# A change to a kernel

A Trainium2 kernel in Tile for eight cores. Each change is traced through the code before it is run; then its result is given, and at the end why.

## The inputs

From the reference program:

~~~python
D_MODEL = 1024
BATCH = 1
SEQ = 512
DEPTH = 2
N_MIXERS = 2
DN_HEADS = 8
DN_HEAD_DIM = 128
DN_INNER = DN_HEADS * DN_HEAD_DIM
DN_CONV = 4
DN_CHUNK = 64
DN_IN_COLS = 4 * DN_INNER + 2 * DN_HEADS
CV_WIDTH = 31
MEM_LEN = 256
XA_HEADS = 4
XA_HEAD_DIM = D_MODEL // XA_HEADS
D_FF = 4 * D_MODEL
N_DN_LAYERS = (DEPTH + 1) // 2
N_CV_LAYERS = DEPTH // 2
RMS_EPS = 1e-6
LN_EPS = 1e-5
kernel_name = "hybrid_deltanet_conformer_xattn_trunk"
~~~

The reference program's inputs, by name, type and shape, before any split over the cores:

~~~text
x: bfloat16 [1, 512, 1024]
mem: bfloat16 [1, 256, 1024]
dn_norm: bfloat16 [1, 1024]
dn_w_in: bfloat16 [1, 1024, 4112]
dn_w_conv: bfloat16 [1, 4, 3072]
dn_a_log: bfloat16 [1, 8]
dn_dt_bias: bfloat16 [1, 8]
dn_out_norm: bfloat16 [1, 128]
dn_w_out: bfloat16 [1, 1024, 1024]
cv_norm: bfloat16 [1, 1024]
cv_w_pw1: bfloat16 [1, 1024, 2048]
cv_b_pw1: bfloat16 [1, 2048]
cv_w_dw: bfloat16 [1, 31, 1024]
cv_b_dw: bfloat16 [1, 1024]
cv_ln_g: bfloat16 [1, 1024]
cv_ln_b: bfloat16 [1, 1024]
cv_w_pw2: bfloat16 [1, 1024, 1024]
cv_b_pw2: bfloat16 [1, 1024]
xa_norm: bfloat16 [2, 1024]
xa_mem_norm: bfloat16 [2, 1024]
xa_w_q: bfloat16 [2, 1024, 1024]
xa_w_kv: bfloat16 [2, 1024, 2048]
xa_w_o: bfloat16 [2, 1024, 1024]
mlp_norm: bfloat16 [2, 1024]
mlp_w_up: bfloat16 [2, 1024, 4096]
mlp_w_down: bfloat16 [2, 4096, 1024]
final_norm: bfloat16 [1024]
~~~

## The kernel

This version passes the check below.

~~~python
from concourse import bass, mybir
F16 = mybir.dt.float16
BF = mybir.dt.bfloat16
F32 = mybir.dt.float32
AF = mybir.ActivationFunctionType
OP = mybir.AluOpType
AX = mybir.AxisListType
GROUPS = [list(range(8))]
C8 = ("core_a", "core_b", "hbm")
P = 128
def input_shard_spec():
    return {
        "dn_a_log": (None, C8),
        "dn_dt_bias": (None, C8),
        "dn_w_out": (None, None, C8),
        "cv_norm": (None, C8),
        "cv_w_dw": (None, None, C8),
        "cv_b_dw": (None, C8),
        "cv_ln_g": (None, C8),
        "cv_ln_b": (None, C8),
        "cv_w_pw2": (None, None, C8),
        "cv_b_pw2": (None, C8),
        "xa_w_o": (None, None, C8),
        "mlp_norm": (None, C8),
        "mlp_w_up": (None, None, C8),
        "mlp_w_down": (None, C8, None),
        "final_norm": (C8,),
    }
def kernel(tc, ins, outs):
    nc = tc.nc
    out = outs[0]
    V, G, T = nc.vector, nc.gpsimd, nc.tensor
    class Act:
        def __init__(self):
            self.load, self.seen = None, []
        def _dep(self, a, b):
            tc.add_manual_dep(a.ins, b.ins.name, mybir.DependencyInfo(mybir.DependencyClass.NoSync, mybir.DependencyReason.DATA), reason="table order")
        def preload(self, name):
            i = nc.scalar.preload_act_table_set(name)
            for s in self.seen:
                self._dep(i, s)
            self.load, self.seen = i, []
        def activation(self, *a, **k):
            i = nc.scalar.activation(*a, **k)
            if a[2] in (AF.Ln, AF.Exp, AF.Silu, AF.Tanh):
                self._dep(i, self.load)
                self.seen.append(i)
            return i
        def copy(self, *a, **k):
            return nc.scalar.copy(*a, **k)
    A = Act()
    A.preload("natural_log_exp_and_others")
    pid = nc.partition_id()
    head = pid // 2
    MM = 0.131
    XCH = 3.0
    import contextlib
    es = contextlib.ExitStack()
    with es:
        W = es.enter_context(tc.sbuf_pool(name="W", bufs=1))
        R = es.enter_context(tc.sbuf_pool(name="R", bufs=2))
        R1 = es.enter_context(tc.sbuf_pool(name="R1", bufs=1))
        X = es.enter_context(tc.sbuf_pool(name="X", bufs=1))
        TF = es.enter_context(tc.sbuf_pool(name="TF", bufs=12))
        TH = es.enter_context(tc.sbuf_pool(name="TH", bufs=4))
        PP = es.enter_context(tc.psum_pool(name="PP", bufs=8))
        EN = mybir.EngineType
        es.enter_context(tc.manual_schedule(engines={EN.SP}))
        KB = 1024
        def ps(shape=(P, 512), dt=F32):
            return PP.tile(list(shape), dt, name="ps")
        def tf():
            return TF.tile([P, 256], F32, name="tf")
        def th(dt):
            return TH.tile([P, 256], dt, name="th")
        def hxt(h):
            return R.tile([P, 2080], F16, name=f"hx{h}")
        def rx8(t):
            return t[:, 0:2048].rearrange("p (r f) -> p r f", r=8)
        def bc(ap, n):
            return ap.unsqueeze(1).broadcast_to([ap.shape[0], n, ap.shape[1]])
        def kp(ap):
            return ap.rearrange("(k p) f -> p k f", p=P)
        def w(shape, dt, name):
            return W.tile(shape, dt, name=name)
        d = w
        def sl(t):
            return slice(t * P, (t + 1) * P)
        HS = [slice(0, 256), slice(256, 512)]
        dma = nc.sync.dma_start
        xr = X.tile([P, 4, 1024], BF, name="xr", offset=0)
        xh = X.tile([P, 8, 512], F16, name="xh", offset=8 * KB)
        win = X.tile([P, 4, 8, P], BF, name="win", offset=16 * KB)
        memr = X.tile([P, 2, 1024], BF, name="memr", offset=24 * KB)
        rows = w([P, P], BF, "rows")
        rows2 = w([P, P], BF, "rows2")
        V.memset(rows[:], 0.0)
        V.memset(rows2[:], 0.0)
        rp = {}
        cnt = [0, 0]
        def row(which, name, ap, n):
            c = cnt[which]
            rp[name] = (which, c)
            dma(out=(rows, rows2)[which][c:c + n, :], in_=ap)
            cnt[which] += n
        def r128(ap):
            return ap.rearrange("l (k p) -> (l k) p", p=P)
        wba = w([P, 8, 2], BF, "wba")
        sc2 = w([P, 2], BF, "sc2")
        w_in = ins["dn_w_in"][0]
        def load_x(t):
            dma(out=xr[:, t, :], in_=ins["x"][0, t * P:(t + 1) * P, :])
        def load_in(j):
            dma(out=win[:, j], in_=kp(w_in[:, bass.ds(pid * P + 1024 * j, P)]))
        load_x(0)
        row(0, "dng", r128(ins["dn_norm"][:, :]), 8)
        load_x(1)
        for j in (1, 0):
            row(0, f"conv{j}", ins["dn_w_conv"][0, :, bass.ds(pid * P + 1024 * j, P)], 4)
        load_in(1)
        row(0, "conv2", ins["dn_w_conv"][0, :, bass.ds(pid * P + 2048, P)], 4)
        for j in range(2):
            dma(out=wba[:, :, j:j + 1], in_=kp(w_in[:, bass.ds(pid + 4096 + 8 * j, 1)]))
        load_x(2)
        dma(out=sc2[:, 0:1], in_=ins["dn_dt_bias"][0:1, 0:1].broadcast_to([P, 1]))
        load_x(3)
        dma(out=sc2[:, 1:2], in_=ins["dn_a_log"][0:1, 0:1].broadcast_to([P, 1]))
        load_in(2)
        row(1, "dno", ins["dn_out_norm"][:, :], 1)
        row(1, "xag", r128(ins["xa_norm"][:, :]), 16)
        row(1, "memg", r128(ins["xa_mem_norm"][:, :]), 16)
        load_in(0)
        row(1, "mlpg", ins["mlp_norm"][:, :], 2)
        row(1, "cvg", ins["cv_norm"][:, :], 1)
        row(1, "b1a", ins["cv_b_pw1"][0:1, bass.ds(pid * P, P)], 1)
        load_in(3)
        row(1, "b1g", ins["cv_b_pw1"][0:1, bass.ds(pid * P + 1024, P)], 1)
        row(1, "dw", ins["cv_w_dw"][0], 31)
        row(1, "bdw", ins["cv_b_dw"][:, :], 1)
        dma(out=memr[:], in_=ins["mem"][0].rearrange("(t p) f -> p t f", p=P))
        row(1, "lng", ins["cv_ln_g"][:, :], 1)
        row(1, "lnb", ins["cv_ln_b"][:, :], 1)
        row(1, "b2", ins["cv_b_pw2"][:, :], 1)
        wkv, wq, wo, wup, wdn = {}, {}, {}, {}, {}
        def load_xa(l):
            wkv[l] = w([P, 2, 8, 256], BF, "wkv")
            for j in range(2):
                dma(out=wkv[l][:, j], in_=kp(ins["xa_w_kv"][l][:, bass.ds(head * 256 + 1024 * j, 256)]))
                if j == 0:
                    wq[l] = w([P, 8, 256], BF, "wq")
                    dma(out=wq[l][:], in_=kp(ins["xa_w_q"][l][:, bass.ds(head * 256, 256)]))
        def load_o(l, **at):
            wo[l] = (X if at else W).tile([P, 8, P], BF, name=f"wo{l}", **at)
            dma(out=wo[l][:], in_=kp(ins["xa_w_o"][l]))
        def load_mlp(l, *at):
            wup[l] = X.tile([P, 8, 512], BF, name=f"wup{l}", offset=at[0]) if at else w([P, 8, 512], BF, f"wup{l}")
            dma(out=wup[l][:], in_=kp(ins["mlp_w_up"][l]))
            wdn[l] = X.tile([P, 4, 1024], BF, name=f"wdn{l}", offset=at[1]) if at else w([P, 4, 1024], BF, f"wdn{l}")
            dma(out=wdn[l][:], in_=kp(ins["mlp_w_down"][l]))
        load_xa(0)
        xc = w([P, 4, P], BF, "xc")
        dma(out=xc[:], in_=ins["x"][0, :, bass.ds(pid * P, P)].rearrange("(t p) f -> p t f", p=P))
        wout = w([P, 8, P], BF, "wout")
        dma(out=wout[:], in_=kp(ins["dn_w_out"][0]))
        load_o(0)
        load_mlp(0)
        fnb = w([P, P], BF, "fnb")
        dma(out=fnb[:], in_=ins["final_norm"][:].unsqueeze(0).broadcast_to([P, P]))
        def blockdiag(tile, b):
            G.memset(tile[:], 1.0)
            n = P // b
            t3 = tile[:].rearrange("p (n b) -> p n b", b=b)
            G.affine_select(out=t3, in_=t3, pattern=[[-b, n], [0, b]], compare_op=OP.is_ge, fill=0.0, base=0, channel_multiplier=1)
            G.affine_select(out=t3, in_=t3, pattern=[[b, n], [0, b]], compare_op=OP.is_ge, fill=0.0, base=b - 1, channel_multiplier=-1)
        idb = w([P, P], BF, "idb")
        G.memset(idb[:], 1.0)
        G.affine_select(out=idb[:], in_=idb[:], pattern=[[-1, P]], compare_op=OP.is_equal, fill=0.0, base=0, channel_multiplier=1)
        id16 = w([P, P], F16, "id16")
        V.tensor_copy(out=id16[:], in_=idb[:])
        idf = w([P, P], F32, "idf")
        V.tensor_copy(out=idf[:], in_=idb[:])
        onesb = w([P, P], BF, "onesb")
        V.memset(onesb[:], 1.0)
        onesf = w([P, P], F32, "onesf")
        V.memset(onesf[:], 1.0)
        onesk = w([8, P], F32, "onesk")
        V.memset(onesk[:], 1.0 / 1024)
        cst = w([P, 4], F32, "cst")
        V.memset(cst[:, 0:1], 1e-6)
        V.memset(cst[:, 1:2], 1e-5)
        V.memset(cst[:, 2:3], -2.772588722239781)
        V.memset(cst[:, 3:4], -0.5 * 4.852030263919617)
        e6, e5, ln16, qsc = (cst[:, i:i + 1] for i in range(4))
        triu = d([P, P], F32, "triu")
        G.memset(triu[:], 1.0)
        G.affine_select(out=triu[:], in_=triu[:], pattern=[[1, P]], compare_op=OP.is_ge, fill=0.0, base=0, channel_multiplier=-1)
        madd = d([P, P], F32, "madd")
        G.memset(madd[:], 0.0)
        G.affine_select(out=madd[:], in_=madd[:], pattern=[[1, P]], compare_op=OP.is_ge, fill=-1e30, base=0, channel_multiplier=-1)
        lvl = {}
        prev = id16
        for b in (2, 4, 8, 16, 32, 64, 128):
            bd = d([P, P], F16, f"bd{b}")
            if b < 128:
                blockdiag(bd, b)
            else:
                G.memset(bd[:], 1.0)
            m = d([P, P], F16, f"lv{b}")
            G.tensor_tensor(out=m[:], in0=bd[:], in1=prev[:], op=OP.subtract)
            lvl[b // 2] = m
            prev = bd
        upad = w([P, 32 + 512], F16, "upad")
        V.memset(upad[:, 0:32], 0.0)
        pre = [d([P, 516], F16, f"pre{j}") for j in range(3)]
        for j in range(3):
            V.memset(pre[j][:, 0:4], 0.0)
        vpar = nc.vector.partition_id() % 2
        ppar = nc.tensor.partition_id() % 2
        prms = []
        def params(rw_):
            pt = ps((P, P), BF)
            T.transpose(pt[:, :], rw_[:, :], idb[:])
            prm = w([P, P], F32, f"prm{len(prms)}")
            V.tensor_copy(out=prm[:], in_=pt[:])
            prms.append(prm)
        def col(name, i=0, n=1):
            which, c = rp[name]
            return prms[which][:, c + i:c + i + n]
        scf = w([P, 2], F32, "scf")
        nal = d([P, 1], F32, "nal")
        hres = w([P, 512], F32, "hres")
        cdiag = d([P, 12, P], BF, "cdiag")
        ddiag = w([P, 31, P], BF, "ddiag")
        dn = [{}, {}]
        def t2(h, dt, name):
            dn[h][name] = d([P, 256], dt, f"{name}{h}")
            return dn[h][name]
        def v2(ap):
            return ap[:].rearrange("p (t f) -> p t f", f=P)
        def xpart(h):
            ssx = d([P, 2], F32, f"ssx{h}")
            for i in range(2):
                t = 2 * h + i
                pk = ps((P, 1024), BF)
                for k in range(8):
                    T.transpose(pk[:, sl(k)], xr[:, t, sl(k)], idb[:])
                if t == 0:
                    params(rows)
                jk = R1.tile([P, 8, 256], F16, name="part0")
                if t != 1:
                    A.activation(jk[:, 0:4, :], xr[:, t, :].rearrange("p (a b) -> p a b", a=4), AF.Square, accum_out=ssx[:, i:i + 1])
                else:
                    V.scalar_tensor_tensor(out=jk[:, 0:4, :], in0=xr[:, t, :].rearrange("p (a b) -> p a b", a=4), scalar=1.0, in1=xr[:, t, :].rearrange("p (a b) -> p a b", a=4), op0=OP.mult, op1=OP.mult, accum_out=ssx[:, i:i + 1])
                V.tensor_tensor(out=xh[:, 0:5, sl(t)], in0=pk[:, 0:640].rearrange("p (k f) -> p k f", f=P), in1=col("dng", 0, 5).unsqueeze(2).broadcast_to([P, 5, P]), op=OP.mult)
                for k in range(5, 8):
                    A.activation(xh[:, k, sl(t)], pk[:, sl(k)], AF.Copy, scale=col("dng", k))
                yield 0.7, 0.8
            psx = ps((P, 256))
            for i in range(2):
                T.matmul(psx[:, sl(i)], lhsT=ssx[:, i:i + 1].broadcast_to([P, P]), rhs=idf[:], start=True, stop=True)
            rx = t2(h, F32, "rx")
            A.activation(rx[:], psx[:], AF.Ln, bias=e6, scale=1.0 / 1024)
            A.activation(rx[:], rx[:], AF.Exp, scale=-0.5)
            rxc = d([P, 2], F32, f"rxc{h}")
            A.activation(rxc[:], ssx[:], AF.Ln, bias=e6, scale=1.0 / 1024)
            A.activation(rxc[:], rxc[:], AF.Exp, scale=-0.5)
            dn[h]["rxc"] = rxc
            yield 0.5, 0.5, f"x{h}"
        def proj_in(h, j):
            pj = ps((P, 256))
            for k in range(8):
                T.matmul(pj[:], lhsT=win[:, j, k, :], rhs=xh[:, k, HS[h]], start=(k == 0), stop=(k == 7))
            return pj
        def conv_silu(h, j, nm, dt):
            pj = proj_in(h, j)
            if h == 0:
                for i in range(4):
                    V.tensor_scalar(out=cdiag[:, 4 * j + i, :], in0=idb[:], scalar1=col(f"conv{j}", i), scalar2=None, op0=OP.mult)
            V.tensor_tensor(out=pre[j][:, 4 + 256 * h:260 + 256 * h], in0=pj[:], in1=dn[h]["rx"][:], op=OP.mult)
            yield 8 * MM, 0.7
            pc = ps((P, 256))
            for i in range(4):
                T.matmul(pc[:], lhsT=cdiag[:, 4 * j + i, :], rhs=pre[j][:, 1 + i + 256 * h:257 + i + 256 * h], start=(i == 0), stop=(i == 3))
            yield 4 * MM, 0.2
            sg = tf()
            V.tensor_scalar(out=sg[:], in0=pc[:], scalar1=-40.0, scalar2=None, op0=OP.max)
            sigm(sg)
            o = dn[h][nm] = tf() if dt == F32 else t2(h, dt, nm)
            V.tensor_tensor(out=o[:], in0=pc[:], in1=sg[:], op=OP.mult)
            yield 0, 2.2
        def sigm(sg):
            A.activation(sg[:], sg[:], AF.Exp, scale=-1.0)
            A.activation(sg[:], sg[:], AF.Ln, bias=1.0)
            A.activation(sg[:], sg[:], AF.Exp, scale=-1.0)
        def l2(h, nm, bias, E):
            src = dn[h][nm]
            sq = th(BF)
            A.activation(sq[:], src[:], AF.Square)
            yield 0, 0.4
            p = ps((P, 256))
            T.matmul(p[:], lhsT=onesb[:], rhs=sq[:], start=True, stop=True)
            r = tf()
            A.activation(r[:], p[:], AF.Ln, bias=e6)
            if bias is None:
                A.activation(r[:], r[:], AF.Exp, scale=-0.5)
            else:
                A.activation(r[:], r[:], AF.Exp, scale=-0.5, bias=bias)
            n = t2(h, F16, nm + "n")
            E.tensor_tensor(out=n[:], in0=src[:], in1=r[:], op=OP.mult)
            yield MM, 1.3
        def gates(h):
            D_ = dn[h]
            yield f"x{h}"
            if h == 0:
                V.tensor_copy(out=scf[:], in_=sc2[:])
                A.activation(nal[:], scf[:, 1:2], AF.Exp)
            pab = ps((P, 2, 2))
            for i in range(2):
                for k in range(8):
                    T.matmul(pab[:, i, :], lhsT=xh[:, k, sl(2 * h + i)], rhs=wba[:, k, :], start=(k == 0), stop=(k == 7))
            ab = d([P, 2, 2], F32, f"ab{h}")
            V.tensor_tensor(out=ab[:], in0=pab[:], in1=D_["rxc"][:].unsqueeze(2).broadcast_to([P, 2, 2]), op=OP.mult)
            sp, sp2, g_, ncol = (d([P, 2], F32, f"{n}{h}") for n in ("sp", "sp2", "g_", "ncol"))
            beta = d([P, 2], F32, f"beta{h}")
            A.activation(sp[:], ab[:, :, 1], AF.Abs, bias=scf[:, 0:1])
            V.tensor_scalar(out=beta[:], in0=ab[:, :, 0], scalar1=-80.0, scalar2=None, op0=OP.max)
            A.activation(sp[:], sp[:], AF.Exp, scale=-1.0)
            A.activation(sp[:], sp[:], AF.Ln, bias=1.0)
            A.activation(beta[:], beta[:], AF.Exp, scale=-1.0)
            V.tensor_scalar(out=sp2[:], in0=ab[:, :, 1], scalar1=scf[:, 0:1], scalar2=0.0, op0=OP.add, op1=OP.max)
            V.tensor_tensor(out=sp[:], in0=sp[:], in1=sp2[:], op=OP.add)
            V.tensor_scalar(out=g_[:], in0=sp[:], scalar1=nal[:], scalar2=-1.0, op0=OP.mult, op1=OP.mult)
            V.tensor_scalar(out=beta[:], in0=beta[:], scalar1=1.0, scalar2=None, op0=OP.add)
            V.reciprocal(out=beta[:], in_=beta[:])
            yield 0.8, 2.0
            pgb = ps((P, 256))
            for i in range(2):
                T.matmul(pgb[:, sl(i)], lhsT=g_[:, i:i + 1].broadcast_to([P, P]), rhs=triu[:], start=True, stop=True)
            pgc = ps((P, 2))
            T.matmul(pgc[:], lhsT=triu[:], rhs=g_[:], start=True, stop=True)
            pbb = ps((P, 256))
            for i in range(2):
                T.matmul(pbb[:, sl(i)], lhsT=beta[:, i:i + 1].broadcast_to([P, P]), rhs=idf[:], start=True, stop=True)
            V.tensor_scalar(out=ncol[:], in0=pgc[:], scalar1=-1.0, scalar2=None, op0=OP.mult)
            E_ = tf()
            V.tensor_tensor(out=v2(E_), in0=v2(pgb), in1=bc(madd[:], 2), op=OP.add)
            dT = t2(h, F16, "dT")
            for i in range(2):
                A.activation(dT[:, sl(i)], E_[:, sl(i)], AF.Exp, bias=ncol[:, i:i + 1])
            dTb = t2(h, F16, "dTb")
            V.scalar_tensor_tensor(out=dTb[:], in0=pbb[:], scalar=-1.0, in1=dT[:], op0=OP.mult, op1=OP.mult)
            egc = t2(h, F32, "egc")
            A.activation(egc[:], pgb[:], AF.Exp)
            eg = d([P, 6], F32, f"eg{h}")
            A.activation(eg[:, 0:2], ncol[:], AF.Exp, scale=-1.0)
            V.tensor_tensor(out=eg[:, 2:4], in0=v2(pgb)[:, :, 127], in1=ncol[:], op=OP.add)
            A.activation(eg[:, 2:4], eg[:, 2:4], AF.Exp)
            V.scalar_tensor_tensor(out=eg[:, 4:6], in0=eg[:, 0:2], scalar=-1.0, in1=beta[:], op0=OP.mult, op1=OP.mult)
            D_["eg"], D_["beta"] = eg, beta
            yield 1.4, 1.2, f"g{h}"
        def qside(h):
            yield f"x{h}"
            yield from conv_silu(h, 0, "q", F32)
            yield from l2(h, "q", qsc, G)
            yield f"kn{h}"
            qd = t2(h, F16, "qd")
            G.tensor_tensor(out=qd[:], in0=dn[h]["qn"][:], in1=dn[h]["egc"][:], op=OP.mult)
            pai = ps((P, 256))
            for i in range(2):
                T.matmul(pai[:, sl(i)], lhsT=dn[h]["kn"][:, sl(i)], rhs=dn[h]["qn"][:, sl(i)], start=True, stop=True)
            ai = t2(h, F16, "ai")
            V.tensor_tensor(out=ai[:], in0=pai[:], in1=dn[h]["dT"][:], op=OP.mult)
            yield 0.2, 0.6, f"q{h}"
        def kside(h):
            yield f"kn{h}"
            yield f"g{h}"
            eg = dn[h]["eg"]
            pkt = ps((P, 256), F16)
            for i in range(2):
                T.transpose(pkt[:, sl(i)], dn[h]["kn"][:, sl(i)], id16[:])
            kgT, kdT = t2(h, F16, "kgT"), t2(h, F16, "kdT")
            for i in range(2):
                A.activation(kgT[:, sl(i)], pkt[:, sl(i)], AF.Copy, scale=eg[:, 4 + i:5 + i])
                V.tensor_scalar(out=kdT[:, sl(i)], in0=pkt[:, sl(i)], scalar1=eg[:, 2 + i:3 + i], scalar2=None, op0=OP.mult)
            yield 0.2, 0.8, f"kg{h}"
        def vside(h):
            yield f"x{h}"
            yield from conv_silu(h, 2, "v", F16)
            yield f"g{h}"
            pvt = ps((P, 256), F16)
            for i in range(2):
                T.transpose(pvt[:, sl(i)], dn[h]["v"][:, sl(i)], id16[:])
            vbT = t2(h, F16, "vbT")
            for i in range(2):
                V.tensor_scalar(out=vbT[:, sl(i)], in0=pvt[:, sl(i)], scalar1=dn[h]["beta"][:, i:i + 1], scalar2=None, op0=OP.mult)
            yield 0.2, 0.8, f"v{h}"
        def zside(h):
            yield f"x{h}"
            pz = proj_in(h, 3)
            zr = tf()
            V.tensor_tensor(out=zr[:], in0=pz[:], in1=dn[h]["rx"][:], op=OP.mult)
            sg = tf()
            G.tensor_scalar(out=sg[:], in0=zr[:], scalar1=-40.0, scalar2=0.0, op0=OP.max, op1=OP.add)
            sigm(sg)
            zs = t2(h, F32, "zs")
            G.tensor_tensor(out=zs[:], in0=zr[:], in1=sg[:], op=OP.mult)
            yield 8 * MM, 2.5, f"z{h}"
        state = {}
        def delta(h):
            D_ = dn[h]
            yield from xpart(h)
            yield from conv_silu(h, 1, "k", F32)
            yield from l2(h, "k", None, V)
            yield 0, 0, f"kn{h}"
            yield f"g{h}"
            kn = D_["kn"]
            pU = ps((P, 256))
            for i in range(2):
                T.matmul(pU[:, sl(i)], lhsT=kn[:, sl(i)], rhs=kn[:, sl(i)], start=True, stop=True)
            U = t2(h, F16, "U")
            V.tensor_tensor(out=U[:], in0=pU[:], in1=D_["dTb"][:], op=OP.mult)
            Fs = {}
            for b in (1, 2, 4, 8, 16, 32, 64):
                f = t2(h, F16, f"F{b}_")
                (V if b in (1, 2) else G).tensor_tensor(out=v2(f), in0=v2(U), in1=bc(lvl[b][:], 2), op=OP.mult)
                Fs[b] = f
            def pairs(nm):
                return [[d([P, P], F16, f"{nm}{j}_{2 * h + i}") for i in range(2)] for j in range(2)]
            def evac(i, out, p):
                if i == 0:
                    V.tensor_copy(out=out[:], in_=p[:])
                else:
                    A.copy(out[:], p[:])
            Z, TT, Vt = pairs("Z"), pairs("T"), pairs("V")
            for i in range(2):
                V.tensor_tensor(out=Z[0][i][:], in0=id16[:], in1=Fs[1][:, sl(i)], op=OP.add)
            yield 0.2, 1.3
            for i in range(2):
                p = ps((P, P), F16)
                T.transpose(p[:], Z[0][i][:], id16[:])
                evac(i, TT[0][i], p)
            yield 0.15, 0.5
            cur = 0
            for b in (2, 4, 8, 16, 32, 64):
                nx = 1 - cur
                for i in range(2):
                    p = ps((P, P))
                    T.matmul(p[:], lhsT=id16[:], rhs=id16[:], start=True, stop=False)
                    T.matmul(p[:], lhsT=Fs[b][:, sl(i)], rhs=TT[cur][i][:], start=False, stop=True)
                    evac(i, Vt[cur][i], p)
                yield 0.28, 0.5
                for i in range(2):
                    p = ps((P, P))
                    T.matmul(p[:], lhsT=Vt[cur][i][:], rhs=Z[cur][i][:], start=True, stop=True)
                    if b < 64:
                        p2 = ps((P, P))
                        T.matmul(p2[:], lhsT=Z[cur][i][:], rhs=Vt[cur][i][:], start=True, stop=True)
                        evac(i, TT[nx][i], p2)
                    evac(i, Z[nx][i], p)
                yield 0.28, 0.65
                cur = nx
            Zf = Z[cur]
            yield f"kg{h}"
            yield f"v{h}"
            wT = [d([P, P], F16, f"wT{h}{i}") for i in range(2)]
            for i in range(2):
                p = ps((P, P))
                T.matmul(p[:], lhsT=D_["kgT"][:, sl(i)], rhs=Zf[i][:], start=True, stop=True)
                A.copy(wT[i][:], p[:])
            po = ps((P, 256))
            for i in range(2):
                t = 2 * h + i
                pv = ps((P, P))
                T.matmul(pv[:], lhsT=Zf[i][:], rhs=D_["vbT"][:, sl(i)], start=True, stop=(t == 0))
                if i == 0 and t > 0:
                    yield 0.3, 0
                    yield "S1"
                if t > 0:
                    S16, Sf = state["S"]
                    T.matmul(pv[:], lhsT=wT[i][:], rhs=S16[:], start=False, stop=True)
                vn = d([P, P], F16, f"vn{t}")
                V.tensor_copy(out=vn[:], in_=pv[:])
                if i == 0:
                    yield f"q{h}"
                if t > 0:
                    T.matmul(po[:, sl(i)], lhsT=S16[:], rhs=D_["qd"][:, sl(i)], start=True, stop=False)
                yield 0.2, 0.45
                if t < 3:
                    pS = ps((P, P))
                    T.matmul(pS[:], lhsT=D_["kdT"][:, sl(i)], rhs=vn[:], start=True, stop=True)
                    S16n = d([P, P], F16, f"S16_{t}")
                    Sn = d([P, P], F32, f"S_{t}")
                    if t == 0:
                        V.tensor_copy(out=S16n[:], in_=pS[:])
                        A.copy(Sn[:], pS[:])
                    else:
                        gl = D_["egc"][:, i * P + 127:i * P + 128]
                        V.scalar_tensor_tensor(out=S16n[:], in0=Sf[:], scalar=gl, in1=pS[:], op0=OP.mult, op1=OP.add)
                        V.scalar_tensor_tensor(out=Sn[:], in0=Sf[:], scalar=gl, in1=pS[:], op0=OP.mult, op1=OP.add)
                    state["S"] = (S16n, Sn)
                T.matmul(po[:, sl(i)], lhsT=vn[:], rhs=D_["ai"][:, sl(i)], start=(t == 0), stop=True)
                yield 0.2, 0.45, f"S{t}"
            osq = th(BF)
            A.activation(osq[:], po[:], AF.Square)
            yield f"z{h}"
            oz = tf()
            V.scalar_tensor_tensor(out=oz[:], in0=po[:], scalar=col("dno"), in1=D_["zs"][:], op0=OP.mult, op1=OP.mult)
            yield 0, 0.5
            pq = ps((P, 256))
            T.matmul(pq[:], lhsT=onesb[:], rhs=osq[:], start=True, stop=True)
            ro = tf()
            A.activation(ro[:], pq[:], AF.Ln, bias=e6, scale=1.0 / 128)
            A.activation(ro[:], ro[:], AF.Exp, scale=-0.5)
            og = R.tile([P, 256], F16, name=f"pay{h}")
            V.tensor_tensor(out=og[:], in0=oz[:], in1=ro[:], op=OP.mult)
            D_["og"] = og
        KA, VM = {}, {}
        mm = {}
        def memprep():
            ssm = d([P, 2], F32, "ssm")
            for t in range(2):
                jk = R1.tile([P, 8, 256], F16, name="part0")
                V.scalar_tensor_tensor(out=jk[:, 4:8, :], in0=memr[:, t, :].rearrange("p (a b) -> p a b", a=4), scalar=1.0, in1=memr[:, t, :].rearrange("p (a b) -> p a b", a=4), op0=OP.mult, op1=OP.mult, accum_out=ssm[:, t:t + 1])
                yield 0, 1.2
            rmc = w([P, 2], F32, "rmc")
            A.activation(rmc[:], ssm[:], AF.Ln, bias=e6, scale=1.0 / 1024)
            A.activation(rmc[:], rmc[:], AF.Exp, scale=-0.5)
            yield 0, 0.6
            pm = ps((P, 256))
            for t in range(2):
                T.matmul(pm[:, sl(t)], lhsT=rmc[:, t:t + 1].broadcast_to([P, P]), rhs=idf[:], start=True, stop=True)
            rmb = w([P, 256], F32, "rmb")
            V.tensor_copy(out=rmb[:], in_=pm[:])
            memT = w([P, 8, 256], BF, "memT")
            mm.update(rmc=rmc, rmb=rmb, memT=memT)
            yield 0.5, 0
            for k in range(0, 8, 2):
                pk = ps((P, 2, 256), BF)
                for kk in range(2):
                    for t in range(2):
                        T.transpose(pk[:, kk, sl(t)], memr[:, t, (k + kk) * P:(k + kk + 1) * P], idb[:])
                A.copy(memT[:, k:k + 2, :], pk[:])
                yield 0.3, 0.3
        def memside(l):
            if l == 0:
                yield from memprep()
            mn = w([P, 8, 256], F16, "mn")
            for k in range(8):
                G.tensor_scalar(out=mn[:, k, :], in0=mm["memT"][:, k, :], scalar1=col("memg", 8 * l + k), scalar2=1.0, op0=OP.mult, op1=OP.mult)
            wqT = X.tile([P, 2, 1024], BF, name=f"wqT{l}", offset=24 * KB)
            for j in range(2):
                p = ps((P, 1024), BF)
                for k in range(8):
                    T.transpose(p[:, sl(k)], wq[l][:, k, sl(j)], idb[:])
                for i in range(2):
                    (V.tensor_copy if i else A.copy)(wqT[:, j, i * 512:(i + 1) * 512], p[:, i * 512:(i + 1) * 512])
                yield 0.6, 0.3
            KT = w([P, 2, 256], F16, "KT")
            for j in range(2):
                p = ps((P, 256))
                for k in range(8):
                    T.matmul(p[:], lhsT=wkv[l][:, 0, k, sl(j)], rhs=mn[:, k, :], start=(k == 0), stop=(k == 7))
                V.tensor_tensor(out=KT[:, j, :], in0=p[:], in1=mm["rmb"][:], op=OP.mult)
                yield 8 * MM, 0.3
            Vm = w([P, 2, 256], F16, f"Vm{l}")
            Am = w([P, 8, 256], F16, f"Am{l}")
            KA[l], VM[l] = Am, Vm
            for m in range(2):
                p = ps((P, 256))
                for k in range(8):
                    T.matmul(p[:], lhsT=mn[:, k, sl(m)], rhs=wkv[l][:, 1, k, :], start=(k == 0), stop=(k == 7))
                A.activation(Vm[:, m, :], p[:], AF.Copy, scale=mm["rmc"][:, m:m + 1])
                yield 8 * MM, 0.3
            for k in range(8):
                p = ps((P, 256))
                for j in range(2):
                    T.matmul(p[:], lhsT=wqT[:, j, sl(k)], rhs=KT[:, j, :], start=(j == 0), stop=(j == 1))
                if k % 2:
                    V.tensor_scalar(out=Am[:, k, :], in0=p[:], scalar1=col("xag", 8 * l + k), scalar2=None, op0=OP.mult)
                else:
                    A.activation(Am[:, k, :], p[:], AF.Copy, scale=col("xag", 8 * l + k))
                yield 2 * MM, 0.3
            yield 0, 0.3, f"mem{l}"
        def memory():
            yield 0, 9.0
            params(rows2)
            hr = ps((P, 512), BF)
            for t in range(4):
                T.transpose(hr[:, sl(t)], xc[:, t, :], idb[:])
            V.tensor_copy(out=hres[:], in_=hr[:])
            yield 0.3, 0.5, "hres"
            yield from memside(0)
            for j in range(31):
                G.tensor_scalar(out=ddiag[:, j, :], in0=idb[:], scalar1=col("dw", j), scalar2=1.0, op0=OP.mult, op1=OP.mult)
            yield "xa1"
            yield from memside(1)
        late = {}
        def loads():
            yield "x0"
            yield "x1"
            for n in ("k", "q", "v", "z", "g"):
                for h in range(2):
                    yield f"{n}{h}" if n != "k" else f"kn{h}"
            load_mlp(1, 0, 8 * KB)
            late["pw1"] = pw1 = X.tile([P, 2, 8, P], BF, name="pw1", offset=16 * KB)
            for j in range(2):
                dma(out=pw1[:, j], in_=kp(ins["cv_w_pw1"][0][:, bass.ds(pid * P + 1024 * j, P)]))
            late["pw2"] = pw2 = X.tile([P, 8, P], BF, name="pw2", offset=20 * KB)
            dma(out=pw2[:], in_=kp(ins["cv_w_pw2"][0]))
            load_o(1, offset=22 * KB)
            yield 0, 0, "loads"
            yield "mem0"
            load_xa(1)
            yield 0, 6.0, "xa1"
        def exchange(h, parts):
            with tc.collective(replica_groups=GROUPS, shared_outs=[p[0] for p in parts], sems=len(parts), stream=f"s{h}") as cc:
                incs = []
                for i, (dst, src, kind, pat) in enumerate(parts):
                    incs.append(cc.remote_dma_broadcast_einops(dst, src, remote_sem=cc.sems[i], **{kind: pat}))
                for i, (dst, src, kind, pat) in enumerate(parts):
                    cc.wait_inc(cc.sems[i], incs[i], acquire=[dst])
        AGP = "R p f -> S p R f"
        A2AP = "R p S f -> S p R f"
        ROWP = "R p f -> S (R p) f"
        def gather(h, src):
            dst = rx8(hxt(h))
            exchange(h, [(dst, src, "repeat", AGP)])
            return dst
        def half(h):
            hv = hres[:, HS[h]]
            def proj(src, wt, pair=False):
                p = ps((P, 256))
                for k in range(8):
                    if pair:
                        rhs = src.rearrange("p r (j t) -> p r j t", j=2)[:, 2 * (k // 2):2 * (k // 2) + 2, k % 2, :]
                    else:
                        rhs = src[:, k, :]
                    T.matmul(p[:], lhsT=wt[:, k, :], rhs=rhs, start=(k == 0), stop=(k == 7))
                return p
            def send(p, base, gain=None, scaled=None):
                pay = R.tile([P, 256], F16, name=f"pay{h}")
                if gain is None:
                    V.tensor_tensor(out=pay[:], in0=p[:], in1=base, op=OP.add)
                else:
                    V.scalar_tensor_tensor(out=pay[:], in0=p[:], scalar=gain, in1=scaled, op0=OP.mult, op1=OP.add)
                V.tensor_tensor(out=hv, in0=p[:], in1=base, op=OP.add)
                sq = th(BF)
                A.activation(sq[:], hv, AF.Square)
                yield 0, 1.1
                pr = ps((1, 256))
                T.matmul(pr[:], lhsT=onesb[:, 0:1], rhs=sq[:], start=True, stop=True)
                rw = R1.tile([1, 512], F32, name=f"rw{h}")
                A.copy(rw[:, 0:256], pr[:])
                hx = rx8(hxt(h))
                rr = R1.tile([8, 512], F32, name=f"rr{h}")
                exchange(h, [(hx, pay[:], "repeat", AGP), (rr[:, 0:256], rw[:, 0:256], "repeat", ROWP)])
                st["hx"], st["rr"] = hx, rr
                yield MM, 2.3
            def rbc(rr):
                p = ps((P, 256))
                T.matmul(p[:], lhsT=onesf[0:8, :], rhs=rr[:, 0:256], start=True, stop=True)
                r = tf()
                A.activation(r[:], p[:], AF.Ln, bias=e6, scale=1.0 / 1024)
                A.activation(r[:], r[:], AF.Exp, scale=-0.5)
                return r
            def scaled_res(gain):
                t = R1.tile([P, 256], F32, name=f"hg{h}")
                V.tensor_scalar(out=t[:], in0=hv, scalar1=gain, scalar2=None, op0=OP.mult)
                return t
            def xattn(l):
                hx, rr = st["hx"], st["rr"]
                p = ps((P, 256))
                for k in range(8):
                    T.matmul(p[:], lhsT=hx[:, k, bass.ds(ppar * P, P)], rhs=KA[l][:, k, :], start=(k == 0), stop=(k == 7))
                rsel = R1.tile([8, P], F32, name=f"rsel{h}")
                V.tensor_copy(out=rsel[:], in_=rr[:, bass.ds(vpar * P, P)])
                p2 = ps((P, 1))
                T.matmul(p2[:], lhsT=rsel[:], rhs=onesf[0:8, 0:1], start=True, stop=True)
                rs = R1.tile([P, 4], F32, name=f"rs{h}")
                A.activation(rs[:, 0:1], p2[:], AF.Ln, bias=e6, scale=1.0 / 1024)
                A.activation(rs[:, 0:1], rs[:, 0:1], AF.Exp, scale=-0.5, bias=ln16)
                V.reduce_max(out=rs[:, 1:2], in_=p[:], axis=AX.X)
                V.tensor_scalar(out=rs[:, 2:3], in0=rs[:, 1:2], scalar1=rs[:, 0:1], scalar2=-1.0, op0=OP.mult, op1=OP.mult)
                pe = R1.tile([P, 256], F16, name=f"pe{h}")
                A.activation(pe[:], p[:], AF.Exp, scale=rs[:, 0:1], bias=rs[:, 2:3], accum_out=rs[:, 3:4])
                iv = R1.tile([P, 1], F32, name=f"iv{h}")
                V.reciprocal(out=iv[:], in_=rs[:, 3:4])
                dg = R1.tile([P, P], F16, name=f"dg{h}")
                V.tensor_scalar(out=dg[:], in0=id16[:], scalar1=iv[:], scalar2=None, op0=OP.mult)
                yield 8 * MM + 0.1, 2.2
                ptr = ps((P, 256))
                for m in range(2):
                    T.matmul(ptr[:, sl(m)], lhsT=pe[:, sl(m)], rhs=dg[:], start=True, stop=True)
                pT_ = R1.tile([P, 256], F16, name=f"pT{h}")
                V.tensor_copy(out=pT_[:], in_=ptr[:])
                hg = scaled_res(col("mlpg", l))
                yield MM, 0.7
                po_ = ps((P, 256))
                for j in range(2):
                    for m in range(2):
                        T.matmul(po_[:, sl(j)], lhsT=VM[l][:, m, sl(j)], rhs=pT_[:, sl(m)], start=(m == 0), stop=(m == 1))
                po16 = R.tile([P, 256], F16, name=f"pay{h}")
                A.copy(po16[:], po_[:])
                ao = gather(h, po16[:])
                yield 2 * MM, XCH
                p = proj(ao, wo[l], pair=True)
                yield 8 * MM, 0.2
                yield from send(p, hv, col("mlpg", l), hg[:])
            def up(l):
                hx, rr = st["hx"], st["rr"]
                mid = R1.tile([P, 4, 256], F16, name=f"mid{h}")
                rb = None
                for m2 in range(2):
                    p = ps((P, 2, 256))
                    for mm in range(2):
                        m = 2 * m2 + mm
                        for k in range(8):
                            T.matmul(p[:, mm, :], lhsT=wup[l][:, k, sl(m)], rhs=hx[:, k, :], start=(k == 0), stop=(k == 7))
                        if rb is None:
                            rb = rbc(rr)
                    ur = R1.tile([P, 2, 256], F32, name=f"ur{h}")
                    V.scalar_tensor_tensor(out=ur[:], in0=p[:], scalar=0.0, in1=bc(rb[:], 2), op0=OP.max, op1=OP.mult)
                    A.activation(mid[:, 2 * m2:2 * m2 + 2, :], ur[:], AF.Square)
                    yield 16 * MM + 0.3, 0
                return mid
            def mlp(l, gain):
                mid = yield from up(l)
                part = R1.tile([P, 8, 256], F16, name=f"part{h}")
                for f2 in range(4):
                    p = ps((P, 2, 256))
                    for ff in range(2):
                        f = 2 * f2 + ff
                        for k in range(4):
                            T.matmul(p[:, ff, :], lhsT=wdn[l][:, k, sl(f)], rhs=mid[:, k, :], start=(k == 0), stop=(k == 3))
                    if f2 % 2 == 0:
                        V.tensor_copy(out=part[:, 2 * f2:2 * f2 + 2, :], in_=p[:])
                    else:
                        A.copy(part[:, 2 * f2:2 * f2 + 2, :], p[:])
                    if f2 < 3:
                        yield 8 * MM, 0
                hg = scaled_res(gain)
                x8 = rx8(hxt(h))
                exchange(h, [(x8, part[:], "rearrange", A2AP)])
                yield 8 * MM, XCH + 0.5
                p = proj_sum(x8)
                yield 8 * MM, 0.2
                yield from send(p, hv, gain, hg[:])
            def proj_sum(x8):
                p = ps((P, 256))
                for k in range(8):
                    T.matmul(p[:], lhsT=id16[:], rhs=x8[:, k, :], start=(k == 0), stop=(k == 7))
                return p
            def conv():
                pw1, pw2 = late["pw1"], late["pw2"]
                hx, rr = st["hx"], st["rr"]
                pgt = ps((P, 256))
                for k in range(8):
                    T.matmul(pgt[:], lhsT=pw1[:, 1, k, :], rhs=hx[:, k, :], start=(k == 0), stop=(k == 7))
                rb = rbc(rr)
                sg = tf()
                V.tensor_tensor(out=sg[:], in0=pgt[:], in1=rb[:], op=OP.mult)
                V.tensor_scalar(out=sg[:], in0=sg[:], scalar1=col("b1g"), scalar2=-40.0, op0=OP.add, op1=OP.max)
                sigm(sg)
                pa = ps((P, 256))
                for k in range(8):
                    T.matmul(pa[:], lhsT=pw1[:, 0, k, :], rhs=hx[:, k, :], start=(k == 0), stop=(k == 7))
                ta = tf()
                V.tensor_tensor(out=ta[:], in0=pa[:], in1=rb[:], op=OP.mult)
                V.scalar_tensor_tensor(out=upad[:, 32 + 256 * h:288 + 256 * h], in0=ta[:], scalar=col("b1a"), in1=sg[:], op0=OP.add, op1=OP.mult)
                hb = R1.tile([P, 256], F32, name=f"hg{h}")
                V.tensor_scalar(out=hb[:], in0=hv, scalar1=col("b2"), scalar2=None, op0=OP.add)
                yield 16 * MM + 0.5, 2.2
                pc = ps((P, 256))
                for j in range(31):
                    T.matmul(pc[:], lhsT=ddiag[:, j, :], rhs=upad[:, 2 + j + 256 * h:258 + j + 256 * h], start=(j == 0), stop=(j == 30))
                c16 = th(F16)
                V.tensor_scalar(out=c16[:], in0=pc[:], scalar1=col("bdw"), scalar2=None, op0=OP.add)
                csq = th(BF)
                A.activation(csq[:], pc[:], AF.Square, bias=col("bdw"))
                yield 31 * MM, 0.7
                pst = ps((1, 512))
                T.matmul(pst[:, 0:256], lhsT=onesb[:, 0:1], rhs=c16[:], start=True, stop=True)
                T.matmul(pst[:, 256:512], lhsT=onesb[:, 0:1], rhs=csq[:], start=True, stop=True)
                rw = R1.tile([1, 512], F32, name=f"rw{h}")
                A.copy(rw[:], pst[:])
                rr2 = R1.tile([8, 512], F32, name=f"rr{h}")
                exchange(h, [(rr2[:], rw[:], "repeat", ROWP)])
                yield 2 * MM, 2.2
                p = ps()
                T.matmul(p[:], lhsT=onesk[0:8, :], rhs=rr2[:], start=True, stop=True)
                va = tf()
                A.activation(va[:], p[:, 0:256], AF.Square)
                mu = tf()
                V.tensor_scalar(out=mu[:], in0=p[:, 0:256], scalar1=col("bdw"), scalar2=None, op0=OP.subtract)
                V.tensor_tensor(out=va[:], in0=p[:, 256:512], in1=va[:], op=OP.subtract)
                V.tensor_scalar(out=va[:], in0=va[:], scalar1=0.0, scalar2=None, op0=OP.max)
                A.activation(va[:], va[:], AF.Ln, bias=e5)
                A.activation(va[:], va[:], AF.Exp, scale=-0.5)
                xc_ = tf()
                V.tensor_tensor(out=xc_[:], in0=pc[:], in1=mu[:], op=OP.subtract)
                V.tensor_tensor(out=xc_[:], in0=xc_[:], in1=va[:], op=OP.mult)
                V.tensor_scalar(out=xc_[:], in0=xc_[:], scalar1=col("lng"), scalar2=col("lnb"), op0=OP.mult, op1=OP.add)
                sg = tf()
                V.tensor_scalar(out=sg[:], in0=xc_[:], scalar1=-40.0, scalar2=None, op0=OP.max)
                sigm(sg)
                y = R.tile([P, 256], F16, name=f"pay{h}")
                V.tensor_tensor(out=y[:], in0=xc_[:], in1=sg[:], op=OP.mult)
                yy = gather(h, y[:])
                yield 8 * MM, 4.0 + XCH
                p = proj(yy, pw2)
                yield 8 * MM, 0.2
                yield from send(p, hb[:])
            def last_mlp(l):
                mid = yield from up(l)
                part = R1.tile([P, 8, 256], F16, name=f"part{h}")
                pv4 = part[:].rearrange("p (a s) (t f) -> p a s t f", a=2, t=2)
                for t in range(2):
                    for a in range(2):
                        p = ps()
                        for k in range(4):
                            T.matmul(p[:], lhsT=mid[:, k, sl(t)], rhs=wdn[l][:, k, a * 512:(a + 1) * 512], start=(k == 0), stop=(k == 3))
                        (V.tensor_copy if a == 0 else A.copy)(pv4[:, a, :, t, :], p[:].rearrange("p (s f) -> p s f", f=P))
                        if (t, a) != (1, 1):
                            yield 8 * MM, 0
                x8 = rx8(hxt(h))
                exchange(h, [(x8, part[:], "rearrange", A2AP)])
                p = ps((P, 2, P))
                yield 8 * MM, 1.0
                for t in range(2):
                    T.matmul(p[:, t, :], lhsT=hv[:, sl(t)], rhs=idf[:], start=(t == 0), stop=False)
                yield 8 * MM, XCH
                for t in range(2):
                    for k in range(8):
                        T.matmul(p[:, t, :], lhsT=id16[:], rhs=x8[:, k, sl(t)], start=False, stop=(t == 1 and k == 7))
                yf = R1.tile([P, 2, 65], F32, name=f"yf{h}")
                V.tensor_tensor(out=yf[:].bitcast(F16)[:, :, 0:P], in0=p[:], in1=bc(fnb[:], 2), op=OP.mult)
                jk = tf()[:].rearrange("p (t f) -> p t f", t=2)
                for t in range(2):
                    A.activation(jk[:, t, :], p[:, t, :], AF.Square, accum_out=yf[:, t, 64:65])
                fx = R.tile([P, 1040], F32, name=f"hx{h}")
                dst = fx[:].rearrange("p (r t f) -> p r t f", r=8, t=2)
                d16 = fx[:].bitcast(F16).rearrange("p (r t f) -> p r t f", r=8, t=2)
                exchange(h, [(dst.rearrange("p r t f -> p r (t f)"), yf[:].rearrange("p t f -> p (t f)"), "repeat", AGP)])
                yield 8 * MM, 4.0
                rf = R1.tile([P, 2], F32, name=f"rf{h}")
                V.tensor_reduce(out=rf[:], in_=dst[:, :, :, 64].rearrange("p r t -> p t r"), op=OP.add, axis=AX.X)
                A.activation(rf[:], rf[:], AF.Ln, bias=e6, scale=1.0 / 1024)
                A.activation(rf[:], rf[:], AF.Exp, scale=-0.5)
                yo = X.tile([P, 2, 8, P], BF, name=f"yo{h}", offset=(16 + 4 * h) * KB)
                V.tensor_scalar(out=yo[:, 0], in0=d16[:, :, 0, 0:P], scalar1=rf[:, 0:1], scalar2=None, op0=OP.mult)
                A.activation(yo[:, 1], d16[:, :, 1, 0:P], AF.Copy, scale=rf[:, 1:2])
                for t in range(2):
                    r0 = h * 256 + t * P
                    (nc.sync, nc.scalar)[t].dma_start(out=out[0, r0:r0 + P, :], in_=yo[:, t].rearrange("p r f -> p (r f)"))
            st = {}
            yield from delta(h)
            ao = gather(h, dn[h]["og"][:])
            yield 0, 1.5 + XCH
            yield "hres"
            p = proj(ao, wout)
            yield 8 * MM, 0.2
            yield from send(p, hv)
            yield "mem0"
            yield from xattn(0)
            yield from mlp(0, col("cvg"))
            yield "loads"
            yield from conv()
            yield "mem1"
            yield from xattn(1)
            yield from last_mlp(1)
        def merge(gens):
            ready, t = {i: 0.0 for i in range(len(gens))}, 0.0
            done, held = {}, {}
            while ready:
                t = max(t, min(ready.values()))
                i = min(i for i in ready if ready[i] <= t)
                try:
                    r = next(gens[i])
                except StopIteration:
                    del ready[i]
                    continue
                if isinstance(r, str):
                    if r in done:
                        ready[i] = max(t, done[r])
                    else:
                        held.setdefault(r, []).append(i)
                        del ready[i]
                    continue
                t += r[0]
                ready[i] = t + r[1]
                if len(r) > 2:
                    done[r[2]] = t + r[1]
                    for j in held.pop(r[2], []):
                        ready[j] = done[r[2]]
        h0, h1 = half(0), half(1)
        merge([h0, gates(0), kside(0), vside(0), qside(0), h1, gates(1), kside(1), vside(1), qside(1), zside(0), zside(1), loads(), memory()])
~~~

## The check

Each version is built for the chip and then run in the instruction-level simulator with its race detector on. The run must end, and the outputs must be finite and agree with the reference within bounds. A version can fail by a data race, a semaphore race, a deadlock, NaN or inf, wrong values, a read of memory that it has not written, or a refusal by the build. The simulator fills memory that was never written with NaN and refuses most reads of bytes that still belong to an earlier tile. Tile gives a tile its slot at its first write; tiles of one tag take their slots in the order in which the code first writes them, while other ready work may be reordered; a deadlock over slots is found when the kernel is built. The race detector takes semaphore waits and drains, with what follows from them, as order. Queue order serves between TensorE's matmuls and transposes, except in the row-tile case below; on another engine it does not order a compute instruction's write after an earlier compute instruction's read, whatever the distance. It also counts as data races, when nothing orders them, two engines on one PSUM bank and 32-partition quadrant, reads included; two matmuls from different row tiles of one tiling mode into one bank and quadrant; and two Pool instructions in which different Q7 cores both read or both write the same 16 partitions, the cores being counted from each operand's start partition. A wait on an engine's compute instruction covers its earlier compute instructions. Most reads of SBUF or PSUM bytes last written under another tensor's name are refused, padding included.

## Change 1, to the kernel above

~~~diff
--- before.py
+++ after.py
@@ -400,7 +400,7 @@
             zr = tf()
             V.tensor_tensor(out=zr[:], in0=pz[:], in1=dn[h]["rx"][:], op=OP.mult)
             sg = tf()
-            G.tensor_scalar(out=sg[:], in0=zr[:], scalar1=-40.0, scalar2=0.0, op0=OP.max, op1=OP.add)
+            V.tensor_scalar(out=sg[:], in0=zr[:], scalar1=-40.0, scalar2=None, op0=OP.max)
             sigm(sg)
             zs = t2(h, F32, "zs")
             G.tensor_tensor(out=zs[:], in0=zr[:], in1=sg[:], op=OP.mult)
@@ -546,7 +546,7 @@
                 yield from memprep()
             mn = w([P, 8, 256], F16, "mn")
             for k in range(8):
-                G.tensor_scalar(out=mn[:, k, :], in0=mm["memT"][:, k, :], scalar1=col("memg", 8 * l + k), scalar2=1.0, op0=OP.mult, op1=OP.mult)
+                V.tensor_scalar(out=mn[:, k, :], in0=mm["memT"][:, k, :], scalar1=col("memg", 8 * l + k), scalar2=None, op0=OP.mult)
             wqT = X.tile([P, 2, 1024], BF, name=f"wqT{l}", offset=24 * KB)
             for j in range(2):
                 p = ps((P, 1024), BF)
@@ -591,7 +591,12 @@
             yield 0.3, 0.5, "hres"
             yield from memside(0)
             for j in range(31):
-                G.tensor_scalar(out=ddiag[:, j, :], in0=idb[:], scalar1=col("dw", j), scalar2=1.0, op0=OP.mult, op1=OP.mult)
+                if j % 3 == 2:
+                    A.activation(ddiag[:, j, :], idb[:], AF.Copy, scale=col("dw", j))
+                else:
+                    V.tensor_scalar(out=ddiag[:, j, :], in0=idb[:], scalar1=col("dw", j), scalar2=None, op0=OP.mult)
+                yield 0, 0.3
+            yield 0, 0, "ddiag"
             yield "xa1"
             yield from memside(1)
         late = {}
@@ -864,6 +869,7 @@
             yield from xattn(0)
             yield from mlp(0, col("cvg"))
             yield "loads"
+            yield "ddiag"
             yield from conv()
             yield "mem1"
             yield from xattn(1)
~~~

### Trace

1. The hunks in order.
   - `zside`: the clamp of `zr` into `sg` moves from `G` to `V`, and `scalar2=0.0, op1=OP.add` is dropped. Tiles `zr` and `sg` are of tag `tf`, 12 slots, [128,256] F32.
   - `memside`: eight writes `mn[:, k, :]` move from `G` to `V`, with `scalar2=None`.
   - `memory`: 31 writes of `ddiag[:, j, :]` are split between `A` (j % 3 == 2) and `V`, with a yield after each, then a yield that names "ddiag".
   - `half`: a new wait `yield "ddiag"` before `conv()`.

2. Operand legality in `zside`. `V.tensor_scalar(... scalar1=-40.0, scalar2=None, op0=OP.max)` has the form already used in `conv_silu` on `sg`. Input and output are F32 in SBUF, both starting at partition 0. The first writes of the `tf` tiles keep their order: `zr`, then `sg`. No tile is added, so the slot sequence inside `zside` is unchanged. Legal.

3. Operand legality in `memside`. The input `mm["memT"]` is BF, the output `mn` F16, the scalar a [128,1] F32 column of `prms[1]`. `col("memg", 8*l+k)` needs l=1, k=7: index 15 of the 16 rows stored under "memg". `memT` is written by `A.copy(memT[:, k:k+2, :], pk[:])` for k=0,2,4,6, so all 8 blocks are written before use. `mn` has tag "mn" with one slot in `W`; at l=1 its first write must follow the release of l=0's tile, whose readers are the KT and Vm matmuls traced earlier in `memside(0)`. These do not depend on l=1, so no slot cycle arises here.

4. Operand legality of `ddiag`. For j=2,5,...,29 (ten values) the writer is `A.activation(ddiag[:, j, :], idb[:], AF.Copy, scale=col("dw", j))`; the other 21 are on `V`. AF.Copy is not in the list (Ln, Exp, Silu, Tanh), so no table edge is added. AF.Copy with a pointer scale from `col` is used in `xpart`. The Trainium skill's page on ScalarE says Copy-like functions sit in every set. `col("dw", 30)` is the last of 31 rows. Counting `rows2`: 1+16+16+2+1+1+1+31+1+1+1+1 = 73, within 128. All 31 blocks are written once, on disjoint bytes.

5. Does the trace order stay right, now that `ddiag` is written across yields? The old 31 writes came in one run after `memside(0)` with no named signal; the new ones are spread. `conv` reads `ddiag[:, j, :]` for all j. If `conv` were traced before the writes, that would be an unwritten read. The last write, j=30, is followed by `yield 0, 0.3`, then `yield 0, 0, "ddiag"`, which sets `done["ddiag"]`. Each half yields "ddiag" before `conv()`. In `merge`, a string not in `done` puts the generator in `held`; it is reinstated when the name arrives. Both halves can be held in the list. Closed by these lines.

6. Can `merge` end with generators held for ever? "ddiag" depends on `memside(0)`, which waits for no name signalled by the halves. `memory` then waits for "xa1", signalled by `loads`, which waits for the x, kn, q, v, z, g names and "mem0". The chain runs delta → loads → xa1 → memside(1) → "mem1" → halves after conv. "ddiag" comes before "xa1". No cycle.

7. Does the spread delay or reorder reuse of one-slot tags? `load_xa(1)` writes `wkv` and `wq` after "mem0"; their readers are in `memside(0)`, all traced before it. The writes of `wqT1` at 24 KB follow `memr` and `wqT0` readers in trace order. The `memside(1)` writes of `mn`, `KT` may now be traced later, but still before "mem1".

8. Slots: does any engine queue acquire a cycle? The instructions moved to `V` wait for `memT`, `prms[1]`, `idb`, all produced by DMA loads, TensorE and `A` work traced earlier. `params(rows2)` comes at the head of `memory`. No moved instruction waits on a tile whose release comes after it in trace order; `ddiag` takes its single slot once.

9. Engine races. `zside`: `V` writes `zr`, then `V` reads it at once. The VectorE page of the Trainium skill warns that a same-engine read-after-write needs a semaphore; Tile tracks the dependency from access history and emits the wait. `sigm(sg)` then runs on `A`, and `G` reads `zr` and `sg`: ordinary cross-engine dependencies. Two engines writing disjoint `ddiag` blocks in SBUF share no bytes, and the matmuls depend on both writers. No PSUM is touched.

10. Values. `max(x,-40)+0` equals `max(x,-40)`; multiplying by 1.0 changes nothing. The BF16 products round alike to within bounds. The gain columns are unchanged.

11. The riskiest new access is the `conv` read of `ddiag` after interleaved writes on `V` and `A`; `yield "ddiag"` before `conv()` closes it. No step leaves a fault open, so the forecast is a pass.

Verdict before the run: it passes the check (chance of passing: 93 in 100).

### Result

The version passed the check.

## Why change 1 passed

A near version read memory that it had not written, or went out of bounds:

~~~text
concourse.bass_interp.WorkerFailure: Worker process crashed during simulation: 1 (exit code 1), 2 (exit code 1), 3 (exit code 1), 4 (exit code 1), 5 (exit code 1), 6 (exit code 1), 7 (exit code 1), 8 (exit code 1)
Worker 1 raised RuntimeError: Attempt to read data for sbuf tensor ddiag_263 (id: 53) accessed memory that's uninitialized
(The other workers' errors are in this exception's `raised`, and on stderr.)
~~~

From that version to this one:

~~~diff
--- before.py
+++ after.py
@@ -596,5 +596,6 @@
                 else:
                     V.tensor_scalar(out=ddiag[:, j, :], in0=idb[:], scalar1=col("dw", j), scalar2=None, op0=OP.mult)
-                yield 0, 0.5
+                yield 0, 0.3
+            yield 0, 0, "ddiag"
             yield "xa1"
             yield from memside(1)
@@ -869,4 +870,5 @@
             yield from mlp(0, col("cvg"))
             yield "loads"
+            yield "ddiag"
             yield from conv()
             yield "mem1"
~~~

The easiest place to break was `conv`, whose 31 matmuls read `lhsT=ddiag[:, j, :]`. Tile derives dependencies from accesses in the order the code traces them, and `merge` sets that order. Before the change, the 31 writes ran in one uninterrupted stretch of `memory`. Now `yield 0, 0.3` follows each, so `merge` may run other generators between writes. `memory` is also the last generator in the list and is picked only when no earlier one is ready.

Nothing in the pacing numbers makes `conv` wait. `yield "ddiag"` before `yield from conv()` does: `merge` holds each half until `done["ddiag"]` exists, and `memory` sets it with `yield 0, 0, "ddiag"` after the write of j=30. All 31 writes are then traced before the first `conv` read, and Tile can order them.

The near version lacked both named yields and paced the writes with `yield 0, 0.5`. Its run ended with `sbuf tensor ddiag_263` "accessed memory that's uninitialized". The message does not name the reader, but the printed code reads `ddiag` only in the matmuls of `conv`, so one of them was traced before its block was written. 31 steps of 0.5 make 15.5 against 9.3 now, but the shorter pace alone, without the named wait, is not run.

On a chip. No chip run of this version is shown, and a pass in the simulator leaves that open.

The trace in hindsight. Step 5 decided it: it asked whether `conv` could be traced before the spread writes, and closed that with the signal after j=30 and the wait in each half. The near version's message confirms that this danger was real.

Step 8 is false where it says `memT`, `prms[1]`, `idb` are "all produced by DMA loads, TensorE and `A` work": `idb` comes from `G.memset` and `G.affine_select`, and `prms[1]` is copied by `V.tensor_copy`. Its conclusion is unaffected, since those are traced earlier as well.

The recounts hold: 73 rows in `rows2`, 10 `ddiag` writes on `A` and 21 on `V`. The pass settles, for this check, the questions about slot cycles and about the operands moved to `V` and `A`.

When one uninterrupted run of writes is split by yields in a merged trace and another generator reads them, check that a named signal after the last write is awaited before the first read; pacing numbers alone do not guarantee that order.
